# Transformer block with state-space, attention and routed expert layers

A Trainium2 kernel in Tile, and a series of changes to it. Each change is traced through the code, then its result is given.

The kernel runs one block over 512 tokens: state-space and attention branches, their merge, a second norm, top-16 routing over eight heads and a pass over all experts. In `experts`, scores of the first ND0 experts are computed early by `deferred` and parked in `self.gd`; `quad` and the main loop reload them as "ga" tiles, weigh them and split each into a "ghi"/"glo" pair, and `value` multiplies four experts at a time. The tokens before `TS` go through `gathered`, a generator advanced by `step()` between these pieces, with up to three row loads ahead in `q`. Matrix products run on TensorE, many of them as high and low parts, VectorE, ScalarE and GpSimd share the elementwise work, and Tile's tile dependencies and slots order them. The expert phase is written under `tc.manual_schedule()`.

## The inputs

The reference program's inputs, by name, type and shape:

~~~text
x: float32 [1, 512, 2048]
c: float32 [1, 2048]
w_ada: float32 [1, 2048, 12288]
b_ada: float32 [1, 12288]
norm1_w: float32 [1, 2048]
w_in: float32 [1, 2048, 7688]
b_forget: float32 [1, 8]
q_norm_w: float32 [1, 128]
k_norm_w: float32 [1, 128]
ssm_A_re: float32 [1, 32, 64]
ssm_A_im: float32 [1, 32, 64]
ssm_log_dt: float32 [1, 32]
ssm_B_re: float32 [1, 32, 64, 16]
ssm_B_im: float32 [1, 32, 64, 16]
ssm_C_re: float32 [1, 32, 16, 64]
ssm_C_im: float32 [1, 32, 16, 64]
ssm_D: float32 [1, 32, 16]
w_glu: float32 [1, 512, 512]
b_glu: float32 [1, 512]
w_ssm_up: float32 [1, 512, 2048]
w_attn_up: float32 [1, 1024, 2048]
w_out: float32 [1, 2048, 2048]
norm2_w: float32 [1, 2048]
w_peer_q: float32 [1, 2048, 2048]
peer_sub_keys: float32 [1, 8, 2, 128, 128]
peer_u: float32 [1, 16384, 2048]
peer_v: float32 [1, 16384, 2048]
~~~

## The kernel

This version passes the check below. Parts that the changes do not touch are left out, as marked.

~~~python
from contextlib import ExitStack
import concourse.bass as bass
import concourse.tile as tile
from concourse import mybir
from concourse.masks import make_identity
F32 = mybir.dt.float32
F32R = mybir.dt.float32r
I32 = mybir.dt.int32
U32 = mybir.dt.uint32
BF = mybir.dt.bfloat16
AF = mybir.ActivationFunctionType
ALU = mybir.AluOpType
PSUM = bass.MemoryType.PSUM
DRAM = bass.MemoryType.DRAM
P = 128
S = 512
D = 2048
KT = D // P
NH = 8
TT = S // P
EPS = 1e-6
NEG = -1e30
TM = S - P
NX = 32
TS = P + NX
TD = S - TS
REP = P // NX if NX else 0
NSX = NX
XS = 0.8
XV = 0.4
PV = 5
VB = 3
QA = -4
LN = 3
VF = 3
LG = 8
WP = 7
XP = 5
TODO = ('', 't', 't', 'g', 't', 'g', 't', 'g')
PE_ROWS = (2, 3, 5, 6, 7, 12)
NA = 3
XT = 5
WT = (0, 1)
NT = 4
W3 = 0
WV = ()
ST = 1
S0 = 75
RS = (0, 1, 3, 4, 5, 6, 7)
SH = (0,) * 8 + (2,) * 8
TW = -(-TD // 32) * 32
CH = [(c, min(P, TD - c)) for c in range(0, TD, P)]
PI = 3.14159265358979
TWO_PI_HI = 6.28125
TWO_PI_MID = 0.0019350051879882812
TWO_PI_LO = 3.0199159819567e-07
MAGIC = 12582912.0
class Builder:
    def __init__(self, ctx, tc, a, out, dbg=None, stop=None):
        self.ctx, self.tc, self.nc, self.a, self.out = ctx, tc, tc.nc, a, out
        self.dbg = dbg or {}
        self.stop = stop
        self.uid = 0
        self.early = []
        self.bg = []
    def pool(self, es, name, bufs=1, space=None, side=None, **kw):
        k = dict(name=name, bufs=bufs, **kw)
        if space is not None:
            k["space"] = space
        if side is not None:
            k["side"] = side
        return es.enter_context(self.tc.tile_pool(**k))
    def t(self, pool, shape, dt=F32, tag=None, bufs=None):
        self.uid += 1
        k = {}
        if bufs is not None:
            k["bufs"] = bufs
        return pool.tile(list(shape), dt, tag=tag, name=f"{tag}_{self.uid}", **k)
    def dump(self, name, ap):
        if name in self.dbg:
            dst, f = self.dbg[name]
            self.nc.sync.dma_start(f(dst), ap)
# ... lines 83 to 87 left out
    def split(self, hi, lo, src, lo_eng=None):
        nc = self.nc
        nc.scalar.copy(hi, src)
        return (lo_eng or nc.vector).tensor_sub(lo, src, hi.bitcast(F32))
# ... lines 92 to 115 left out
    def background(self, *gens):
        self.bg.extend(gens)
    def tick(self):
        for b in self.bg:
            b[2] += b[1]
            while b[2] >= 1 and b[0]:
                b[2] -= 1
                try:
                    next(b[0][0])
                except StopIteration:
                    b[0].pop(0)
                    b[2] += 1
# ... lines 128 to 158 left out
    def exp_small(self, pool, x, shape, tag):
        V = self.nc.vector
# ... lines 161 to 236 left out
    def ada(self, m, q, pool, bufs=None, tag="adaw"):
        nc = self.nc
        c0 = m * D + q * S
        acc = self.t(pool, [P, S], F32, "acc" if bufs else tag, bufs=1 if bufs else None)
        for i in range(KT):
            w = self.t(pool, [P, S], F32, tag, bufs=bufs)
            nc.sync.dma_start(w, self.wa[:, i, c0:c0 + S])
            col = self.cond[:, i:i + 1]
            if i == 0:
                nc.vector.tensor_scalar(acc, w, col, None, op0=ALU.mult)
            else:
                nc.vector.scalar_tensor_tensor(acc, w, col, acc, op0=ALU.mult, op1=ALU.add)
        ps = self.t(self.ptp, [P, 4], F32, "tp")
        for c in range(4):
            nc.tensor.matmul(ps[:, c:c + 1], acc[:, c * P:(c + 1) * P], self.ones[:, 0:1], start=True, stop=True)
        s = slice(m * KT + q * 4, m * KT + q * 4 + 4)
        nc.vector.tensor_add(self.modc[:, s], ps, self.col1[:, s])
    def mcol(self, m, k):
        return self.modc[:, m * KT + k:m * KT + k + 1]
    def pcol(self, m, k):
        return self.modp[:, (m - 2) * KT + k:(m - 2) * KT + k + 1]
    def permute(self, pool, m0, n):
        nc = self.nc
        r = n * KT
        tp = self.t(self.ptp, [P, P], F32, "tp")
        nc.tensor.transpose(tp[0:r], self.modc[:, m0 * KT:m0 * KT + r], self.ident)
        rows = self.t(pool, [r, P], F32, "pmr", bufs=1)
        nc.scalar.copy(rows, tp[0:r])
        nc.sync.dma_start(self.md[m0 - 2:m0 - 2 + n].rearrange("m (k c) -> (m k) c", c=P), rows)
        back = self.t(pool, [r, 4, 32], F32, "pmb", bufs=1)
        for m in range(n):
            nc.sync.dma_start(back[m * KT:(m + 1) * KT],
                              self.md[m0 - 2 + m].rearrange("(g k c) -> k g c", g=4, c=32))
        tp = self.t(self.ptp, [P, P], F32, "tp")
        nc.tensor.transpose(tp[:, 0:r], back.rearrange("k g c -> k (g c)"), self.ident[0:r, 0:r])
        nc.vector.tensor_copy(self.modp[:, (m0 - 2) * KT:(m0 - 2) * KT + r], tp[:, 0:r])
# ... lines 273 to 470 left out
    def s5_setup(self, loads):
        nc, a, cp = self.nc, self.a, self.cpool
        J = 16
# ... lines 474 to 488 left out
        def nt(tag):
            return self.t(self.s5w, [P, J], F32, tag)
# ... lines 491 to 634 left out
    def s5_tile(self, m, jj, bt, u):
# ... lines 636 to 645 left out
        V = nc.vector
# ... lines 647 to 764 left out
        def score(t):
            n = (t + 1) * P
            q0 = slice(t * P, n)
            sm = self.t(ap, [P, 2], F32, "sm", bufs=4)
            ps = self.t(self.ptp, [P, S], F32, "tp")
            nc.tensor.matmul(ps[:, 0:n], q[:, q0], k[:, 0:n], start=True, stop=True)
            s = ss[t] = self.t(ap, [P, S], F32, "S", bufs=3)
            nc.vector.scalar_tensor_tensor(s[:, 0:n], ps[:, 0:n], self.cq[:, t, h:h + 1], ncum[:, 0:n],
                                           op0=ALU.add, op1=ALU.add)
            nc.vector.tensor_add(s[:, q0], s[:, q0], self.mask)
            nc.vector.tensor_reduce(sm[:, 0:1], s[:, 0:n], op=ALU.max, axis=mybir.AxisListType.X, negate=True)
            nc.scalar.activation(s[:, 0:n], s[:, 0:n], AF.Exp, bias=sm[:, 0:1], accum_out=sm[:, 1:2])
            nc.vector.reciprocal(sm[:, 1:2], sm[:, 1:2])
            nc.scalar.activation(s[:, 0:n], s[:, 0:n], AF.Copy, scale=sm[:, 1:2])
# ... lines 779 to 786 left out
        def value(t):
            pT = pts.pop(t)
            po = self.t(self.ptp, [P, P], F32, "tp")
            c = slice((h % 2) * P, (h % 2) * P + P)
            for j in range(t + 1):
                nc.tensor.matmul(po, v[j // 2][:, j % 2, c], pT[:, j * P:(j + 1) * P], start=j == 0, stop=j == t)
            nc.scalar.copy(y[:, t * P:(t + 1) * P], po)
# ... lines 794 to 803 left out
    def half_glu(self):
        nc, yp = self.nc, self.yp
        gs = []
        for m in range(4):
            g = self.u[m]
            nc.scalar.activation(g, g, AF.Gelu)
            hi, lo = self.t(yp, [P, S], F32R, "y"), self.t(yp, [P, S], F32R, "y")
            self.split(hi, lo, g)
            gs.append((hi, lo))
        out = []
        for n0 in range(0, 4, 2):
            ps = self.proj(self.a["w_glu"][0], 4, n0 * P, 2 * P, lambda k: gs[k], self.pmm, "mm")
            for i in range(2):
                n = n0 + i
# ... lines 818 to 823 left out
        return out
    def gates(self, jp, pool, tag):
        nc, w = self.nc, self.a["w_in"][0]
        r = []
        for base in (3592, 5640):
            ps = self.proj(w, KT, base + jp * 256, 256, lambda k: self.h[k], self.pmm, "mm")
            for i in range(2):
                sg = self.t(pool, [P, S], F32, tag)
# ... lines 832 to 834 left out
    def merge(self, jp, sg, ys, ya):
        nc = self.nc
        pu = self.proj(self.a["w_ssm_up"][0], 4, jp * 256, 256, lambda k: ys[k], self.pmx, "mx")
        for i in range(2):
            nc.vector.tensor_mul(sg[i], sg[i], pu[i])
        pa = self.proj(self.a["w_attn_up"][0], 8, jp * 256, 256, lambda k: ya[k], self.pmx, "mx")
        for i in range(2):
            nc.vector.tensor_mul(sg[2 + i], sg[2 + i], pa[i])
            m = self.t(self.apool, [P, S], F32, "a")
            nc.gpsimd.tensor_add(m, sg[i], sg[2 + i])
            self.dump(f"mg{jp * 2 + i}", m)
            self.mg.append(m)
    def wout(self, es):
        nc = self.nc
        act = []
        for k in range(KT):
            hi, lo = self.t(self.hpool, [P, S], F32R, "h"), self.t(self.hpool, [P, S], F32R, "h")
            self.split(hi, lo, self.mg[k])
            act.append((hi, lo))
        rp = self.pool(es, "wo", side="right")
        x2t = self.a["x"][0].rearrange("(b t) (g c) -> g t b c", t=32, g=4)
        self.sacc = self.t(self.n2p, [P, S], F32, "sacc")
        self.x2 = []
        xls = []
        def load(q):
            xl = self.t(rp, [P, 16, P], F32, "xl", bufs=2)
            for g in (0, 2, 1, 3):
                nc.sync.dma_start(xl[g * 32:(g + 1) * 32], x2t[g, :, :, q * P:(q + 1) * P])
            xls.append(xl)
        load(0)
        for q in range(4):
            if q < 3:
                load(q + 1)
            ps = [self.t(self.pmm if i < 2 else self.pmx, [P, S], F32, "mm" if i < 2 else "mx") for i in range(4)]
            for k0 in range(0, KT, 2):
                hi, lo = self.wunit(self.a["w_out"][0], k0, 2, q * P, S, "cols")
                for i in range(4):
                    for k in range(2):
                        ah, al = act[k0 + k]
                        c = slice(i * P, (i + 1) * P)
                        self.mm3(ps[i], hi[:, k, c], lo[:, k, c], ah, al, k0 + k == 0, k0 + k == KT - 1)
            for i in range(4):
                n = q * 4 + i
                x2 = self.t(self.apool, [P, S], F32, "a")
                nc.vector.transpose(x2.rearrange("p (b t) -> p b t", t=32), xls[q][:, :, i * 32:(i + 1) * 32])
                nc.vector.scalar_tensor_tensor(x2, ps[i], self.pcol(2, n), x2, op0=ALU.mult, op1=ALU.add)
                self.x2.append(x2)
                if n == 0:
                    nc.scalar.activation(self.sacc, x2, AF.Square)
                elif n == KT - 1:
                    self.slast = self.t(self.n2p, [P, S], F32, "dg")
                    nc.scalar.activation(self.slast, x2, AF.Square)
                else:
                    sq = self.t(rp, [P, S], F32, "sq", bufs=2)
                    nc.scalar.activation(sq, x2, AF.Square)
                    nc.vector.tensor_add(self.sacc, self.sacc, sq)
                for g in range(4):
                    nc.sync.dma_start(self.x2d[g, n], x2[g * 32:(g + 1) * 32, TS:S])
                if i == 0:
                    row = self.t(rp, [P, 2, 4, P], F32, "row", bufs=1)
                self.rows(row, x2, n, 1)
# ... lines 896 to 910 left out
    def norm2(self, hss):
        nc, rp = self.nc, self.n2p
        ps = self.t(self.ptp, [P, TT], F32, "tp")
        for t in range(TT):
            for i, sq in enumerate((self.sacc, self.slast)):
                nc.tensor.matmul(ps[:, t:t + 1], sq[:, t * P:(t + 1) * P], self.ones[:, 0:1], start=i == 0, stop=i == 1)
        ms, rs, tm = (self.t(rp, [P, TT], F32, f"n2{x}") for x in range(3))
        nc.vector.tensor_scalar(ms, ps, 1.0 / D, EPS, op0=ALU.mult, op1=ALU.add)
        self.rsqrt(rs, ms, tm)
        dg = self.t(rp, [P, S], F32, "dg").rearrange("p (t c) -> p t c", t=TT)
        for t in range(TT):
            nc.vector.tensor_scalar(dg[:, t], self.ident, rs[:, t:t + 1], None, op0=ALU.mult)
        rb = self.t(self.pA, [P, S], F32, "A", bufs=2)
        for t in range(TT):
            nc.tensor.matmul(rb[:, t * P:(t + 1) * P], self.ones, dg[:, t], start=True, stop=True)
        a2 = self.t(rp, [P, KT], F32, "a2")
        nc.vector.scalar_tensor_tensor(a2, self.modp[:, 2 * KT:3 * KT], 1.0, self.col1[:, 112:128],
                                       op0=ALU.add, op1=ALU.mult)
        self.h2 = []
        self.h2s = []
        yield
        hfs = []
        def scaled(k):
            if k < KT:
                hf = self.t(rp, [P, S], F32, "hf", bufs=3)
                nc.vector.scalar_tensor_tensor(hf, self.x2[k], a2[:, k:k + 1], rb, op0=ALU.mult, op1=ALU.mult)
                hfs.append(hf)
        scaled(0)
        for k in range(KT):
            scaled(k + 1)
            hf, sh = hfs.pop(0), self.pcol(3, k)
            for pool, c, dst in ((self.h2p, slice(P, S), self.h2), (self.h2sp, slice(0, P), self.h2s)):
                n = c.stop - c.start
                hi, lo = self.t(pool, [P, n], F32R, "hi", bufs=KT), self.t(pool, [P, n], F32R, "lo", bufs=KT)
                nc.scalar.activation(hi, hf[:, c], AF.Identity, bias=sh)
                nc.vector.scalar_tensor_tensor(lo, hf[:, c], sh, hi.bitcast(F32), op0=ALU.add, op1=ALU.subtract)
                dst.append((hi, lo))
            hs = self.t(rp, [P, TS], F32, "hs", bufs=4)
            nc.gpsimd.tensor_scalar(hs, hf[:, 0:TS], 1.0, sh, op0=ALU.mult, op1=ALU.add)
            hss.append(hs)
            yield
    def norm2_rows(self, hss):
        for k in range(KT):
            if k % 4 == 0:
                row = self.t(self.n2p, [P, 2, 4, P], F32, "row", bufs=1)
            self.rows(row, hss.pop(0), k, 0)
            yield
    def top16(self, l, pool, n):
        V = self.nc.vector
        for v, i, src in l:
            V.max(out=v[:, 0:8], in_=src)
        for v, i, src in l:
            V.max_index(i[:, 0:8], v[:, 0:8], src)
        ws = [self.t(pool, [P, n], F32, "tk", bufs=2) for _ in l]
        for w, (v, i, src) in zip(ws, l):
            V.match_replace(out=w, in_to_replace=v[:, 0:8], in_values=src, imm_value=-3.0e38)
        for w, (v, i, src) in zip(ws, l):
            V.max(out=v[:, 8:16], in_=w)
        for w, (v, i, src) in zip(ws, l):
            V.max_index(i[:, 8:16], v[:, 8:16], w)
    def routes(self, es, norm, rows, opened, early):
# ... lines 972 to 976 left out
        NU = NH * 4
# ... lines 978 to 984 left out
        def split(u):
            if u < NU:
                hi = self.t(self.wpool, [P, 4, 256], F32R, "whi", bufs=2)
                lo = self.t(self.wpool, [P, 4, 256], F32R, "wlo", bufs=2)
                self.split(hi, lo, wfs.pop(u), G)
                ws[u] = hi, lo
                load(u + 3)
        def tick():
            while todo:
                try:
                    next(todo[0])
                    return
                except StopIteration:
                    todo.pop(0)
# ... lines 999 to 1010 left out
        for h in range(NH):
            pd = [self.t(pq, [P, TM], F32, "pd", bufs=3) for n in range(2)]
            pss = self.t(pq, [P, 256], F32, "ps", bufs=1)
            for j in range(4):
# ... lines 1015 to 1020 left out
                def dense(n, k):
# ... lines 1022 to 1024 left out
                    self.mm3(pd[n], hi[:, k, c], lo[:, k, c], a, b, kk == 0, kk == KT - 1)
                def first(k):
                    kk = 4 * j + k
                    a, b = self.h2s[kk]
# ... lines 1029 to 1046 left out
            if h == 0:
                ep = opened()
                rt = self.rt = [self.t(self.rtp, [P, TT, NH, 16], F32, f"rt{x}") for x in range(3)]
                iota = self.t(ep, [P, 16], F32, "io16")
                G.iota(iota, pattern=[[1, 16]], base=0, channel_multiplier=0, allow_small_or_imprecise_dtypes=True)
            qs = self.t(ep, [P, 2, P], F32, "qs", bufs=2)
            qt = self.t(ep, [P, 2, S], F32, "qt", bufs=2)
            for i in range(2):
                nc.scalar.copy(qt[:, i, P:S], pd[i])
            nc.scalar.copy(qs.rearrange("p t d -> p (t d)"), pss)
            todo.append(self.choose(h, ep, qs, qt, iota))
        return (x for g in todo for x in g)
    def choose(self, h, ep, qs, qt, iota):
        nc, V, G = self.nc, self.nc.vector, self.nc.gpsimd
        mm = nc.tensor.matmul
        rt = self.rt
        skn = self.skn.pop(0)
        yield
        tp = self.t(self.ptp, [P, 2, 2, P], F32, "tp")
        for i in range(2):
            nc.tensor.transpose(tp[:, 0, i], qs[:, i], self.ident)
        for i in range(2):
            nc.tensor.transpose(tp[:, 1, i], skn[:, i], self.ident)
        skt = self.t(ep, [P, 2, P], F32, "skt", bufs=2)
        nc.scalar.copy(qt[:, :, 0:P], tp[:, 0])
        nc.scalar.copy(skt, tp[:, 1])
        yield
        sv = self.t(ep, [P, TT, 2, 16], F32, "sv", bufs=2)
        si = self.t(ep, [P, TT, 2, 16], U32, "si", bufs=2)
        scs = []
        for i in range(2):
            pc = self.t(self.ptp, [P, TT, P], F32, "tp")
            for t in range(TT):
                mm(pc[:, t], qt[:, i, t * P:(t + 1) * P], skt[:, i], start=True, stop=True)
            sc = self.t(ep, [P, TT, P], F32, "sc", bufs=2)
            nc.scalar.copy(sc, pc)
            scs.append(sc)
        yield
        for i in range(2):
            for t in range(0, TT, 2):
                self.top16([(sv[:, t + e, i], si[:, t + e, i], scs[i][:, t + e]) for e in range(2)], ep, P)
                yield
        tv = self.t(ep, [P, TT, 16], F32, "tv", bufs=2)
        ti = self.t(ep, [P, TT, 16], U32, "ti", bufs=2)
        def pairs(t):
            l = []
            for e in range(t, t + 2):
                cd = self.t(ep, [P, 16, 16], F32, "cd", bufs=2)
                V.tensor_tensor(cd, sv[:, e, 0, :, None].to_broadcast([P, 16, 16]),
                                sv[:, e, 1, None, :].to_broadcast([P, 16, 16]), op=ALU.add)
                l.append((tv[:, e], ti[:, e], cd.rearrange("p a b -> p (a b)")))
            return l
        for t in range(0, TT, 2):
            self.top16(pairs(t), ep, 256)
            yield
        w = rt[2][:, :, h, :]
        sm = self.t(ep, [P, TT, 1], F32, "smx", bufs=2)
        tv2 = self.t(ep, [P, TT, 16], F32, "tv2", bufs=2)
        V.tensor_sub(tv2, tv, tv[:, :, 0:1].to_broadcast([P, TT, 16]))
        sf = self.t(ep, [P, TT, 2, 16], F32, "sf", bufs=2)
        V.tensor_copy(sf, si)
        es = []
        for i in range(2):
            u = self.t(ep, [P, TT, 16], U32, "ru", bufs=2)
            V.tensor_scalar(u, ti, 4 if i == 0 else 15, None,
                            op0=ALU.logical_shift_right if i == 0 else ALU.bitwise_and)
            f = self.t(ep, [P, TT, 16], F32, "rf", bufs=2)
            V.tensor_copy(f, u)
            eq = self.t(ep, [P, TT * 16, 16], F32, "eq", bufs=2)
            V.tensor_tensor(eq, f.rearrange("p t s -> p (t s)")[:, :, None].to_broadcast([P, TT * 16, 16]),
                            iota[:, None, :].to_broadcast([P, TT * 16, 16]), op=ALU.is_equal)
            e4 = eq.rearrange("p (t s) r -> p t s r", t=TT)
            G.tensor_mul(e4, e4, sf[:, :, i, None, :].to_broadcast([P, TT, 16, 16]))
            es.append(e4)
            if i == 0:
                yield
        nc.scalar.activation(tv2, tv2, AF.Exp)
        yield
        for i in range(2):
            V.tensor_reduce(rt[i][:, :, h, :], es[i], op=ALU.add, axis=mybir.AxisListType.X)
            if i == 0:
                yield
        V.tensor_reduce(sm, tv2, op=ALU.add, axis=mybir.AxisListType.X)
        V.reciprocal(sm, sm)
        V.tensor_mul(w, tv2, sm.to_broadcast([P, TT, 16]))
    def spread(self, es, rt):
        nc, V, G = self.nc, self.nc.vector, self.nc.gpsimd
        sp = self.pool(es, "spread", side="right")
        iota = self.t(sp, [P, P], F32, "io")
        if TW > TD:
            G.memset(iota, 0.0)
            for r in range(0, TW - TD, 4):
                n = min(4, TW - TD - r)
                nc.sync.dma_start(self.wd[:, :, TD + r:TD + r + n],
                                  iota[:, None, 0:n * 32].to_broadcast([P, 4, n * 32]).rearrange(
                                      "p g (t c) -> p g t c", c=32))
        G.iota(iota, pattern=[[1, P]], base=0, channel_multiplier=0, allow_small_or_imprecise_dtypes=True)
        f2 = [r.rearrange("p t h s -> p t (h s)") for r in rt]
        cols = []
        for i in range(3):
            tp = self.t(self.ptp, [P, TM], F32, "tp")
            for t in range(1, TT):
                nc.tensor.transpose(tp[:, (t - 1) * P:t * P], f2[i][:, t], self.ident)
            c = self.t(sp, [P, TD], F32, f"col{i}")
            nc.scalar.copy(c, tp[:, NX:TM])
            cols.append(c)
        V.scalar_tensor_tensor(self.idf, f2[0][:, 0:2], 128.0, f2[1][:, 0:2], op0=ALU.mult, op1=ALU.add)
        V.tensor_copy(self.ids, self.idf[:, 0])
        if NX:
            for r in range(REP):
                c = slice(r * NSX, (r + 1) * NSX)
                nc.sync.dma_start(self.idx[r * NX:(r + 1) * NX, 0], self.idf[0:NX, 1, c])
                nc.sync.dma_start(self.idx[r * NX:(r + 1) * NX, 1], f2[2][0:NX, 1, c])
        yield
        B = 4
        io = iota[:, None, :].to_broadcast([P, B, P])
        NG = TD // B
        built = []
        ev = None
        def col(i, n):
            return cols[i][:, n * B:(n + 1) * B, None].to_broadcast([P, B, P])
        for n in range(NG + 2):
            if NX and n == 8:
                V.tensor_copy(self.idxi, self.idx[:, 0])
            if n < NG:
                la = self.t(sp, [P, B, P], F32, "la", bufs=4)
                rb = self.t(sp, [P, B, P], F32, "rb", bufs=4)
                m = n % 4
                V.tensor_tensor(la, io, col(0, n), op=ALU.is_equal)
                if m == 3:
                    for q in range(B):
                        c = slice(n * B + q, n * B + q + 1)
                        V.tensor_scalar(rb[:, q], iota, cols[1][:, c], cols[2][:, c], op0=ALU.is_equal, op1=ALU.mult)
                else:
# ... lines 1181 to 1187 left out
            if n >= 2:
                la, rb = built.pop(0)
                e = (n - 2) % 2
                ps = self.t(self.pep, [P, B, P], F32, "V", bufs=4)
                if e == 0:
                    ev = self.t(sp, [P, 4, 2 * B, 32], F32, "ev", bufs=2)
                for q in range(B):
                    nc.tensor.matmul(ps[:, q], la[:, q], rb[:, q], start=True, stop=True)
                nc.scalar.copy(ev[:, :, e * B:(e + 1) * B].rearrange("p g q c -> p q g c"),
                               ps.rearrange("p q (g c) -> p q g c", g=4))
                if e:
                    t0 = (n - 3) * B
                    nc.sync.dma_start(self.wd[:, :, t0:t0 + 2 * B], ev)
            yield
    def gathered(self, gp):
        nc, V, G = self.nc, self.nc.vector, self.nc.gpsimd
        u, v = self.a["peer_u"][0], self.a["peer_v"][0]
        NS = NH * 16
        groups = [(NS, self.ids, self.rt[2][:, 0].rearrange("p h s -> p (h s)"))]
        if NX:
            groups.append((NSX, self.idxi, self.idx[:, 1]))
        todo = []
        for gi, (n, ids, _) in enumerate(groups):
            todo += [(src, ids, s) for src in (u, v) for s in range(n)] + [(None, gi, 0)]
        q = []
        def ahead():
            if todo:
                src, ids, s = todo.pop(0)
                g = self.t(gp, [P, D], F32, "g", bufs=3)
                if src is None:
                    nc.sync.dma_start(g[0:NX if ids else P], self.hx[P if ids else 0:TS if ids else P, 1])
                else:
                    G.indirect_dma_start(out=g, out_offset=None, in_=src,
                                         in_offset=bass.IndirectOffsetOnAxis(ap=ids[:, s:s + 1], axis=0))
                q.append(g)
        used = [0]
        def ahead_g():
            while used[0]:
                used[0] -= 1
                ahead()
        self.ahead_g = ahead_g
        def rows(e, gi):
            t = self.t(gp, [P, D], F32, "big", bufs=1)
            if gi == 0:
                nc.sync.dma_start(t, self.hx[0:P, e])
            else:
                for r in range(REP):
                    nc.sync.dma_start(t[r * NX:(r + 1) * NX], self.hx[P:TS, e])
            return t
        hr = rows(0, 0)
        for _ in range(3):
            ahead()
        yield
        for gi, (n, _, w) in enumerate(groups):
            if gi:
                hr = rows(0, gi)
# ... lines 1244 to 1246 left out
            for s in range(n):
                g = q.pop(0)
                V.scalar_tensor_tensor(g, g, 1.0, hr, op0=ALU.mult, op1=ALU.mult, accum_out=av[:, s:s + 1])
                used[0] += 1
# ... lines 1251 to 1270 left out
            for c4 in range(4):
                c = slice(c4 * S, (c4 + 1) * S)
                dg = self.t(self.up, [P, 4, P], F32, "ut", bufs=2)
                for i in range(4):
# ... lines 1275 to 1293 left out
    def experts(self, route):
        nc, V, G = self.nc, self.nc.vector, self.nc.gpsimd
        E = 128
        ND0 = self.nd0
        up = self.up
        with ExitStack() as es:
            u = self.a["peer_u"][0].rearrange("(n e) d -> n e d", e=P)
            u = u.rearrange("n (b e) (g d) -> n g e b d", e=32, g=4)
            v2 = self.a["peer_v"][0].rearrange("(n g e) d -> n e g d", g=4, e=P)
            ufs, vfs, vsp = {}, {}, {}
            def load_u(i):
                if i < E:
                    t = ufs[i] = self.t(up, [P, 4, S], F32, "uf", bufs=2)
                    for g in (0, 2, 1, 3):
                        nc.sync.dma_start(t[g * 32:(g + 1) * 32], u[i, g])
            def load_v(n):
                if n >= 2 * E - 8:
                    n = {0: 0, 2: 2, 4: 4, 6: 6}.get(n - 2 * E + 8)
                    if n is not None:
                        t = self.t(up, [P, 4, S], F32, "uf", bufs=2)
                        nc.sync.dma_start(t, v2[E // 4 - 1, :, :, n * 256:(n + 2) * 256])
                        for i in range(2):
                            vfs[2 * E - 8 + n + i] = t[:, :, i * 256:(i + 1) * 256]
                else:
                    t = vfs[n] = self.t(vp, [P, 4, 256], F32, "vf", bufs=VF)
                    nc.sync.dma_start(t, v2[n // 8, :, :, (n % 8) * 256:(n % 8 + 1) * 256])
            def split_v(n):
                if n < 4 * E:
                    vhi = self.t(vp, [P, 4, P], F32R, "vhi", bufs=VB)
                    vlo = self.t(vp, [P, 4, P], F32R, "vlo", bufs=VB)
                    self.split(vhi, vlo, vfs[n // 2][:, :, n % 2 * P:n % 2 * P + P], G)
                    vsp[n] = vhi, vlo
                    if n % 2:
                        vfs.pop(n // 2)
                        load_v(n // 2 + VF)
            def trans_u(i, c):
# ... lines 1330 to 1333 left out
                lo = self.t(up, [P, 4, P], F32R, "ulo", bufs=5)
                self.split(hi, lo, ut, V if c % 2 == 0 and i >= ND0 else G)
                if c == 3:
                    ufs.pop(i)
                    load_u(i + 2)
                return hi, lo
            def score(i, c, hl):
                for k in range(4):
                    kk = 4 * c + k
                    a, b = (x[:, NX:TM] for x in self.h2[kk])
                    self.mm3(pas[i], hl[0][:, k], hl[1][:, k], a, b, kk == 0, kk == KT - 1)
            def gelu(i, f=AF.Gelu):
                ga = self.t(up, [P, TD], F32, "ga", bufs=4)
                nc.scalar.activation(ga, pas.pop(i), f)
                return ga
            pas = {}
            def scores(i, cur, mid):
                nxt = []
                pas[i] = self.t(self.pA, [P, TD], F32, "A", bufs=2)
                for c in range(4):
                    score(i, c, cur[c])
                    if i + 1 < E:
                        nxt.append(trans_u(i + 1, c))
                    mid(c)
                return gelu(i, AF.Copy), nxt
            wts = {}
            def load_w(i):
                if i < E:
                    wt = wts[i] = self.t(vp, [P, TW], F32, "wt", bufs=3)
                    nc.sync.dma_start(wt, self.wd[i].rearrange("g (t j) c -> (g t) (j c)", t=32))
            def weights(i):
                pw = self.t(vp, [P, TW], F32, "wT", bufs=1)
                V.transpose(pw.rearrange("p (t j) -> p j t", t=32), wts.pop(i).rearrange("p (j c) -> p j c", c=32))
                load_w(i + 3)
                return pw[:, 0:TD]
            def times(ga, i):
                V.tensor_mul(ga, ga, weights(i))
            def pair():
                return self.t(ep, [P, TD], F32R, "ghi", bufs=7), self.t(ep, [P, TD], F32R, "glo", bufs=7)
            def halves(ga):
                ghi, glo = pair()
                self.split(ghi, glo, ga)
                return ghi, glo
            def value(quad, gs, dt):
                vhi, vlo = vsp.pop(16 * quad + dt)
                po = self.t(self.pep, [P, TD], F32, "V", bufs=4)
                for e in range(4):
                    self.mm3(po, vhi[:, e], vlo[:, e], gs[e][0], gs[e][1], e == 0, e == 3)
                if quad == 0:
                    nc.scalar.copy(acc[:, dt], po)
                else:
                    V.tensor_add(acc[:, dt], acc[:, dt], po)
                split_v(16 * quad + dt + VB)
            nxt = []
            def early(j):
# ... lines 1389 to 1394 left out
            n = 0
            def deferred(tick):
                nonlocal n, nxt
                ga, nxt = scores(n, nxt, lambda c: tick())
                nc.sync.dma_start(self.gd[n], ga)
                n += 1
            def last():
                next(rest, None)
            while n < self.prep:
                deferred(last)
            for _ in rest:
                pass
            self.end_routes()
            self.pep = self.pool(es, "pep", 1, PSUM)
            gat = self.gathered(self.pool(es, "gath", side="right"))
            def step(*_):
                next(gat, None)
            vp = self.pool(es, "exv")
            for i in range(VF):
                load_v(i)
            with ExitStack() as ds:
                spread = self.spread(ds, self.rt)
                deferred(lambda: None)
                next(spread)
                left, k = TD // 4 + 2, 4 * (ND0 - 3 - n)
                credit = 0.0
                def mid():
                    nonlocal credit, k
                    credit += left / k
                    while credit > 0.5:
                        credit -= 1
                        next(spread, None)
                    self.ahead_g and self.ahead_g()
                self.ahead_g = None
                while n < ND0 - 3:
                    deferred(mid)
                    step()
                for _ in spread:
                    pass
            ep = self.pool(es, "ex")
            acc = self.t(ep, [P, KT, TD], F32, "acc")
            for i in range(3):
                load_w(i)
            gas = []
            def load_ga(i):
                if i < ND0:
                    ga = self.t(up, [P, TD], F32, "ga", bufs=4)
                    nc.sync.dma_start(ga, self.gd[i])
                    gas.append(ga)
            def weigh(i):
                ga = gas.pop(0)
                nc.scalar.activation(ga, ga, AF.Gelu)
                times(ga, i)
                load_ga(i + 3)
                return ga
            prev, gs = [], []
            def quad():
                late = mul = None
                for i in range(6):
                    if late:
                        V.tensor_sub(*late)
                        late = None
                        load_ga(i + 1)
                    if mul:
                        V.tensor_mul(*mul)
                        ghi, glo = pair()
                        nc.scalar.copy(ghi, mul[0])
                        late = glo, mul[0], ghi.bitcast(F32)
                        prev.append((ghi, glo))
                        mul = None
                    if i < 4:
                        ga = gas.pop(0)
                        nc.scalar.activation(ga, ga, AF.Gelu)
                        mul = ga, ga, weights(i)
                    yield
            at = 4 * (n - ND0)
            first = quad()
            def tick():
                nonlocal at
                self.ahead_g()
                if at >= QA:
                    next(first, None)
                at += 1
            for i in range(3):
                load_ga(i)
            while n < ND0:
                deferred(tick)
                step()
            for i in range(VB):
                split_v(i)
            for _ in first:
                pass
            if True:
                extra = 0.0
                for i in range(4, E):
                    full = i >= ND0
                    extra += XS if full else XV
                    more = extra >= 1
                    extra -= more
                    if full:
                        pas[i] = self.t(self.pA, [P, TD], F32, "A", bufs=2)
                        cur, nxt = nxt, []
                        todo = dict(enumerate(TODO))
                        if not more:
                            todo[XP] = ""
                    else:
                        todo = {5: "g", 7: "g" if more else ""}
                    for p in range(0 if full else 4, 8):
                        if not full and p == PV:
                            ga = weigh(i)
                        if p < 4:
                            score(i, p, cur[p])
                            if p == 3:
                                ga = gelu(i)
                        else:
                            value(i // 4 - 1, prev, 4 * (i % 4) + p - 4)
                        self.ahead_g()
                        if full and p == WP:
                            times(ga, i)
                        for x in todo.get(p, ""):
                            if x == "g" and (i < E - 1 or p < LG):
                                step()
                            elif x == "t" and i + 1 < E:
                                nxt.append(trans_u(i + 1, len(nxt)))
                    gs.append(halves(ga))
                    if i % 4 == 3:
                        prev, gs = gs, []
                xs = []
                def load_x(dt):
                    if dt < KT:
                        x = self.t(up, [P, S], F32, "uhi", bufs=5)
                        src = self.x2d[dt // 4, 4 * (dt % 4):4 * (dt % 4) + 4]
                        nc.sync.dma_start(x[:, 0:TD], src.rearrange("k c t -> (k c) t"))
                        xs.append(x)
                def finish(q):
                    for t, (c, n) in enumerate(CH):
# ... lines 1531 to 1533 left out
                        o = self.t(up, [P, S], F32, "ulo", bufs=5)
                        nc.scalar.copy(o[0:n], ps[0:n].rearrange("p d c -> p (d c)"))
                        nc.sync.dma_start(self.out[0, TS + c:TS + c + n, q * S:(q + 1) * S], o[0:n])
                for dt in range(4):
                    load_x(dt)
                for dt in range(KT):
                    value(E // 4 - 1, prev, dt)
                    V.scalar_tensor_tensor(acc[:, dt], acc[:, dt], self.mcol(5, dt), xs.pop(0)[:, 0:TD],
                                           op0=ALU.mult, op1=ALU.add)
                    load_x(dt + 4)
                    self.ahead_g()
                    step()
                    if dt % 4 == 1 and dt > 4:
                        finish(dt // 4 - 1)
                for _ in gat:
                    self.ahead_g()
                finish(3)
    def build(self):
        nc, tc, a, ctx = self.nc, self.tc, self.a, self.ctx
        self.ptp = self.pool(ctx, "ptp", 2, PSUM)
        self.setup()
        self.dram = self.pool(ctx, "dram", 1, DRAM)
# ... lines 1556 to 1607 left out
        if self.stop == "b":
            return
        r2 = ctx.enter_context(ExitStack())
        pmx = ctx.enter_context(ExitStack())
        self.pmx = self.pool(pmx, "pmx", 3, PSUM)
        self.sgp = self.pool(r2, "sg", 6)
# ... lines 1614 to 1621 left out
        ys = self.half_glu()
        self.mg = []
        for jp in range(8):
            self.merge(jp, sg, ys, yh)
            if jp < 7:
                sg = self.gates(jp + 1, self.sgp, "sg")
            for n in range(3 * jp // 2, 3 * (jp + 1) // 2):
                self.ada(3 + n % 3, n // 3, self.yp, tag="y")
        self.permute(self.sgp, 2, 3)
        r2.close()
        if self.stop == "m":
            return
        n2 = ctx.enter_context(ExitStack())
        wo = ctx.enter_context(ExitStack())
        self.n2p = self.pool(n2, "n2", side="right")
        self.wout(wo)
        wo.close()
        left.close()
        left = ctx.enter_context(ExitStack())
        self.rtp = self.pool(left, "rt")
        self.idf = self.t(self.rtp, [P, 2, P], F32, "idf")
        self.ids = self.t(self.rtp, [P, P], I32, "ids")
        if NX:
            self.idx = self.t(self.rtp, [P, 2, NSX], F32, "idx")
            self.idxi = self.t(self.rtp, [P, NSX], I32, "idxi")
        self.h2p = self.pool(left, "h2d")
        self.up = self.pool(left, "up")
        e1 = ctx.enter_context(ExitStack())
        self.h2sp = self.pool(e1, "h2s")
        pmx.close()
        ppm.close()
        self.pA = self.pool(ctx, "pA", 1, PSUM)
        def opened():
            n2.close()
            apool.close()
            return self.pool(e1, "ep")
        def end_routes():
            e1.close()
            right.close()
        self.end_routes = end_routes
        hss = []
        norm = self.norm2(hss)
        self.prep = 5
        with tc.manual_schedule():
            self.experts(lambda early: self.routes(e1, norm, self.norm2_rows(hss), opened, early))
def make(tc, args, out, dbg=None, stop=None):
    with ExitStack() as ctx:
        Builder(ctx, tc, args, out, dbg, stop).build()
_INS = ["x", "c", "w_ada", "b_ada", "norm1_w", "w_in", "b_forget", "q_norm_w", "k_norm_w",
        "ssm_A_re", "ssm_A_im", "ssm_log_dt", "ssm_B_re", "ssm_B_im", "ssm_C_re", "ssm_C_im", "ssm_D",
        "w_glu", "b_glu", "w_ssm_up", "w_attn_up", "w_out", "norm2_w", "w_peer_q", "peer_sub_keys",
        "peer_u", "peer_v"]
def kernel(**inputs):
    import numpy as np
    from concourse import bacc
    from concourse.bass_utils import run_bass_kernel_spmd
    nc = bacc.Bacc("TRN2", target_bir_lowering=False, num_devices=1)
    arrays, args = {}, {}
    for name in _INS:
        arr = np.ascontiguousarray(inputs[name])
        arrays[f"in_{name}_dram"] = arr
        args[name] = nc.dram_tensor(f"in_{name}_dram", arr.shape, mybir.dt.from_np(arr.dtype),
                                    kind="ExternalInput").ap()
    out = nc.dram_tensor("out_0_dram", (1, S, D), F32, kind="ExternalOutput").ap()
    with tile.TileContext(nc) as tc:
        make(tc, args, out)
    r = run_bass_kernel_spmd(nc, [arrays], core_ids=[0])
    return r.results[0]["out_0_dram"]
~~~

## The check

Each version is built for the chip and then run in the instruction-level simulator with its race detector on. The run must end, and the outputs must be finite and agree with the reference within bounds. A version can fail by a data race (a PSUM bank conflict among them), a semaphore race, a deadlock, NaN or inf, wrong values, a read of memory that it has not written, or a refusal by the build. The simulator fills memory that was never written with NaN and refuses most reads of bytes that still belong to an earlier tile. Tile gives a tile its slot at its first write; tiles of one tag take their slots in the order in which the code first writes them, while other ready work may be reordered; a deadlock over slots is found when the kernel is built.

## Change 1, to the kernel above

~~~diff
--- before.py
+++ after.py
@@ -29,8 +29,8 @@
 XS = 0.8
 XV = 0.4
 PV = 5
+GH = 7
 VB = 3
-QA = -4
 LN = 3
 VF = 3
 LG = 8
@@ -1088,16 +1088,15 @@
                 yield
         tv = self.t(ep, [P, TT, 16], F32, "tv", bufs=2)
         ti = self.t(ep, [P, TT, 16], U32, "ti", bufs=2)
-        def pairs(t):
+        for t in range(0, TT, 2):
             l = []
             for e in range(t, t + 2):
                 cd = self.t(ep, [P, 16, 16], F32, "cd", bufs=2)
                 V.tensor_tensor(cd, sv[:, e, 0, :, None].to_broadcast([P, 16, 16]),
                                 sv[:, e, 1, None, :].to_broadcast([P, 16, 16]), op=ALU.add)
                 l.append((tv[:, e], ti[:, e], cd.rearrange("p a b -> p (a b)")))
-            return l
-        for t in range(0, TT, 2):
-            self.top16(pairs(t), ep, 256)
+            yield
+            self.top16(l, ep, 256)
             yield
         w = rt[2][:, :, h, :]
         sm = self.t(ep, [P, TT, 1], F32, "smx", bufs=2)
@@ -1118,14 +1117,11 @@
             e4 = eq.rearrange("p (t s) r -> p t s r", t=TT)
             G.tensor_mul(e4, e4, sf[:, :, i, None, :].to_broadcast([P, TT, 16, 16]))
             es.append(e4)
-            if i == 0:
-                yield
+        yield
         nc.scalar.activation(tv2, tv2, AF.Exp)
         yield
         for i in range(2):
             V.tensor_reduce(rt[i][:, :, h, :], es[i], op=ALU.add, axis=mybir.AxisListType.X)
-            if i == 0:
-                yield
         V.tensor_reduce(sm, tv2, op=ALU.add, axis=mybir.AxisListType.X)
         V.reciprocal(sm, sm)
         V.tensor_mul(w, tv2, sm.to_broadcast([P, TT, 16]))
@@ -1361,17 +1357,14 @@
                 if i < E:
                     wt = wts[i] = self.t(vp, [P, TW], F32, "wt", bufs=3)
                     nc.sync.dma_start(wt, self.wd[i].rearrange("g (t j) c -> (g t) (j c)", t=32))
-            def weights(i):
+            def times(ga, i):
                 pw = self.t(vp, [P, TW], F32, "wT", bufs=1)
                 V.transpose(pw.rearrange("p (t j) -> p j t", t=32), wts.pop(i).rearrange("p (j c) -> p j c", c=32))
+                V.tensor_mul(ga, ga, pw[:, 0:TD])
                 load_w(i + 3)
-                return pw[:, 0:TD]
-            def times(ga, i):
-                V.tensor_mul(ga, ga, weights(i))
-            def pair():
-                return self.t(ep, [P, TD], F32R, "ghi", bufs=7), self.t(ep, [P, TD], F32R, "glo", bufs=7)
             def halves(ga):
-                ghi, glo = pair()
+                ghi = self.t(ep, [P, TD], F32R, "ghi", bufs=GH)
+                glo = self.t(ep, [P, TD], F32R, "glo", bufs=7)
                 self.split(ghi, glo, ga)
                 return ghi, glo
             def value(quad, gs, dt):
@@ -1441,52 +1434,18 @@
                     ga = self.t(up, [P, TD], F32, "ga", bufs=4)
                     nc.sync.dma_start(ga, self.gd[i])
                     gas.append(ga)
-            def weigh(i):
-                ga = gas.pop(0)
-                nc.scalar.activation(ga, ga, AF.Gelu)
-                times(ga, i)
-                load_ga(i + 3)
-                return ga
-            prev, gs = [], []
-            def quad():
-                late = mul = None
-                for i in range(6):
-                    if late:
-                        V.tensor_sub(*late)
-                        late = None
-                        load_ga(i + 1)
-                    if mul:
-                        V.tensor_mul(*mul)
-                        ghi, glo = pair()
-                        nc.scalar.copy(ghi, mul[0])
-                        late = glo, mul[0], ghi.bitcast(F32)
-                        prev.append((ghi, glo))
-                        mul = None
-                    if i < 4:
-                        ga = gas.pop(0)
-                        nc.scalar.activation(ga, ga, AF.Gelu)
-                        mul = ga, ga, weights(i)
-                    yield
-            at = 4 * (n - ND0)
-            first = quad()
-            def tick():
-                nonlocal at
-                self.ahead_g()
-                if at >= QA:
-                    next(first, None)
-                at += 1
-            for i in range(3):
-                load_ga(i)
+            load_ga(0)
             while n < ND0:
-                deferred(tick)
+                deferred(self.ahead_g)
                 step()
             for i in range(VB):
                 split_v(i)
-            for _ in first:
-                pass
             if True:
+                for i in range(1, 3):
+                    load_ga(i)
+                prev, gs = [], []
                 extra = 0.0
-                for i in range(4, E):
+                for i in range(E):
                     full = i >= ND0
                     extra += XS if full else XV
                     more = extra >= 1
@@ -1501,17 +1460,23 @@
                         todo = {5: "g", 7: "g" if more else ""}
                     for p in range(0 if full else 4, 8):
                         if not full and p == PV:
-                            ga = weigh(i)
+                            ga = gas.pop(0)
+                            nc.scalar.activation(ga, ga, AF.Gelu)
+                            times(ga, i)
+                            load_ga(i + 3)
                         if p < 4:
                             score(i, p, cur[p])
                             if p == 3:
                                 ga = gelu(i)
-                        else:
+                        elif i >= 4:
                             value(i // 4 - 1, prev, 4 * (i % 4) + p - 4)
                         self.ahead_g()
                         if full and p == WP:
                             times(ga, i)
-                        for x in todo.get(p, ""):
+                        w = todo.get(p, "") if i >= 4 else ""
+                        if i < 4:
+                            w = ""
+                        for x in w:
                             if x == "g" and (i < E - 1 or p < LG):
                                 step()
                             elif x == "t" and i + 1 < E:
@@ -1661,7 +1626,7 @@
         self.end_routes = end_routes
         hss = []
         norm = self.norm2(hss)
-        self.prep = 5
+        self.prep = 6
         with tc.manual_schedule():
             self.experts(lambda early: self.routes(e1, norm, self.norm2_rows(hss), opened, early))
 def make(tc, args, out, dbg=None, stop=None):
~~~

The change removes `quad()` and runs the first four experts inside the main loop, moves yields in `choose`, names the "ghi" depth `GH`, and raises `self.prep` to 6. Two things are to be checked: whether "ga", "ghi" and "glo" always have a free slot when the next tile is first written, and whether `prev` holds its four pairs before `value` first reads them.

During the last `deferred` calls only `load_ga(0)` keeps a "ga" slot; each `deferred` tile leaves with its DMA to `self.gd[n]`. Rows 1 and 2 make three. Expert `i` loads row `i + 3` at `p == PV`, so rows `i` to `i + 3` fill the four slots, and the last readers of row `i`, in `halves(ga)`, are written before the next expert's load. From `ND0` on, `gelu(i)` opens one tile per expert, released the same way.

Each expert opens one "ghi"/"glo" pair at its end. At the fourth of a quad, four pairs in `prev` and three in `gs` make seven. That expert's `value` calls, `dt` 12 to 15, are the last readers of `prev` and precede `halves`, so the eighth pair's slot is released by earlier code.

Experts 0 to 3 are deferred rows and skip `value` through `elif i >= 4`. At `i` = 3, `prev, gs = gs, []` hands over four pairs, and `value(0, prev, 0)` first reads them at `i` = 4. The moved yields keep the order inside `choose`, and `for _ in rest` still drains it. `self.prep = 6` moves one `deferred` call ahead of that drain, and `while n < ND0` still stores each row once.

Verdict: it passes the check.

Result: the version passed the check.

## Change 2, on top of change 1

~~~diff
--- before.py
+++ after.py
@@ -1473,10 +1473,7 @@
                         self.ahead_g()
                         if full and p == WP:
                             times(ga, i)
-                        w = todo.get(p, "") if i >= 4 else ""
-                        if i < 4:
-                            w = ""
-                        for x in w:
+                        for x in todo.get(p, ""):
                             if x == "g" and (i < E - 1 or p < LG):
                                 step()
                             elif x == "t" and i + 1 < E:
@@ -1626,7 +1623,7 @@
         self.end_routes = end_routes
         hss = []
         norm = self.norm2(hss)
-        self.prep = 6
+        self.prep = 5
         with tc.manual_schedule():
             self.experts(lambda early: self.routes(e1, norm, self.norm2_rows(hss), opened, early))
 def make(tc, args, out, dbg=None, stop=None):
~~~

The change lets the main loop follow `todo` for the first four experts too, so that `step()` also runs there, and sets `self.prep` back to 5. Two things are to be checked: whether `gathered` finds a loaded tile in `q` at each of the earlier steps, and whether routing and `spread` still finish before their results are read with one fewer `deferred(last)` pass.

`gathered` calls `ahead()` three times before its first yield, and "g" has three slots. In the printed loop every tile taken with `g = q.pop(0)` raises `used[0]`, and `ahead_g` loads one replacement per count. For a deferred expert `todo` names `p` = 5 and, when `more` is set, `p` = 7. `extra` runs 0.4, 0.8, 1.2, 0.6 over the first four, so five steps are added. `self.ahead_g()` stands before the `for x in` loop at every `p`, so each added step meets a refilled `q`, the relation that later deferred experts already have. The index tiles are complete too, since `for _ in spread` ends before this loop.

With `self.prep = 5`, `last` advances `rest` at most 20 times instead of 24. `for _ in rest` then drains what is left before `self.end_routes()`, and `spread` reads `self.rt` only afterwards. `k` is computed from the actual `n`, so the pacing of the 90 remaining `spread` yields adapts, and `for _ in spread` finishes them before `load_w` reads `self.wd`. `while n < ND0` still stores every deferred row once.

Verdict: it passes the check.

Result: the version passed the check.

## Change 3, to the kernel above

~~~diff
--- before.py
+++ after.py
@@ -30,7 +30,7 @@
 XV = 0.4
 PV = 5
 VB = 3
-QA = -4
+QA = -6
 LN = 3
 VF = 3
 LG = 8
@@ -1466,6 +1466,7 @@
                         ga = gas.pop(0)
                         nc.scalar.activation(ga, ga, AF.Gelu)
                         mul = ga, ga, weights(i)
+                        load_ga(i + 3)
                     yield
             at = 4 * (n - ND0)
             first = quad()
~~~

The change lowers `QA` to -6, so that `quad()` starts two ticks earlier among the deferred experts, and adds `load_ga(i + 3)` after `weights(i)`. Two things are to be checked: whether `gas` yields each expert's tile exactly once and in order with both `load_ga` calls in `quad()`, and whether the four "ga" slots suffice for those loads and the tiles that `deferred` takes between them.

`gas` starts with rows 0, 1, 2. `load_ga(i + 3)` appends 3, 4, 5, 6 and `load_ga(i + 1)` appends 3, 4, 5, 6 again. After four pops rows 4, 3, 5, 4, 6, 5, 6 would remain, and `weigh(5)` would take row 3. That is a fault of values; slots are settled earlier, when the kernel is built.

`at` starts at -12, so `QA = -6` puts `i` = 0 and 1 on the last two ticks of the second of three `deferred` calls. Rows 0, 1, 2 and the new row 3 fill the four "ga" slots; row 4, at `i` = 1, waits for row 0. That leaves by `V.tensor_sub(*late)` at `i` = 2, after `trans_u(ND0, 0)` in the third call.

In between, the second call's `AF.Copy` activation opens another "ga" tile, behind row 4, and holds ScalarE. `trans_u`'s `nc.scalar.copy(hi, src)` stands behind it, and its `lo` subtraction, on `V` for even `c`, needs `hi`. Both queues are strict FIFO by the Trainium skill's PSUM page, and the code's order stands, so `tensor_sub(*late)` never comes up and row 4 never loads.

Verdict: it deadlocks.

Result: the version deadlocked.

~~~text
DeadlockException: Deadlock detected!
Tile ga_3310_17424 (needed by I-17425, InstDMACopy from kernel.py::1442) is waiting for a slot of tag 'ga' of pool 'up' (bufs=4); all of that tag's slots are held by ga_3269_17234, ga_3270_17236, ga_3271_17238, ga_3301_17390.
If the tiles on a line above must be live at the same time, raise bufs= for their tag or give some of them another tag.
  line 1687, in kernel: with tile.TileContext(nc) as tc:
~~~
